# A change to a kernel

A Trainium2 kernel in Tile for eight cores. Each change is traced through the code before it is run; then its result is given, and at the end why.

## The inputs

From the reference program:

~~~python
D_MODEL = 2048
BATCH = 1
SEQ = 256
DEPTH = 1
HEAD_DIM = 64
Q_BLOCK = 128
A_GROUPS = ((128, 1), (512, 4), (2048, 16))
A_HEADS_PER_GROUP = 4
A_HEADS = A_HEADS_PER_GROUP * len(A_GROUPS)
B_HEADS = 8
B_KV_HEADS = 2
B_WINDOW = 128
C_HEADS = 12
C_KV_HEADS = 2
CMP_BLOCK = 32
CMP_STRIDE = 16
CMP_HIDDEN = 256
SLC_BLOCK = 64
SLC_TOPK = 16
C_WINDOW = 512
N_BRANCHES = 3
D_FF = 5632
RMS_EPS = 1e-6
NEG_INF = -1e30
A_OUT = A_HEADS_PER_GROUP * HEAD_DIM
B_OUT = B_HEADS * HEAD_DIM
C_OUT = C_HEADS * HEAD_DIM
A_QKV_COLS = 3 * A_HEADS * HEAD_DIM
B_Q_COLS = B_HEADS * HEAD_DIM
B_KV_COLS = 2 * B_KV_HEADS * HEAD_DIM
C_Q_COLS = C_HEADS * HEAD_DIM
C_KV_COLS = 6 * C_KV_HEADS * HEAD_DIM
C_GATE_COLS = 3 * C_HEADS
GATE_COLS = N_BRANCHES * D_MODEL
IN_COLS = A_QKV_COLS + B_Q_COLS + B_KV_COLS + C_Q_COLS + C_KV_COLS + C_GATE_COLS + GATE_COLS
kernel_name = 'hybrid_dilated_sink_nsa_macaron'
_drawn_inputs = setup_float32
def setup_float32(seed: int = 0) -> dict:
    key = jax.random.key(0)
    ks = jax.random.split(key, 18)
    f32 = jnp.float32
    def dense(k, shape, fan_in):
        return jax.random.normal(k, shape, f32) * (fan_in ** -0.5)
    def gain(k, shape):
        return 1.0 + 0.05 * jax.random.normal(k, shape, f32)
    return {
        'x': jax.random.normal(ks[0], (BATCH, SEQ, D_MODEL), f32),
        'ffn1_norm': gain(ks[1], (DEPTH, D_MODEL)),
        'ffn1_w_gu': dense(ks[2], (DEPTH, D_MODEL, 2 * D_FF), D_MODEL),
        'ffn1_w_down': dense(ks[3], (DEPTH, D_FF, D_MODEL), D_FF),
        'mix_norm': gain(ks[4], (DEPTH, D_MODEL)),
        'w_in': dense(ks[5], (DEPTH, D_MODEL, IN_COLS), D_MODEL),
        'qk_gain': gain(ks[6], (DEPTH, 3, 2, HEAD_DIM)),
        'sinks': 0.5 * jax.random.normal(ks[7], (DEPTH, B_HEADS), f32),
        'cmp_pos': 0.02 * jax.random.normal(ks[8], (DEPTH, 2, CMP_BLOCK, HEAD_DIM), f32),
        'cmp_w1': dense(ks[9], (DEPTH, 2, CMP_BLOCK * HEAD_DIM, CMP_HIDDEN), CMP_BLOCK * HEAD_DIM),
        'cmp_w2': dense(ks[10], (DEPTH, 2, CMP_HIDDEN, HEAD_DIM), CMP_HIDDEN),
        'w_branch_a': dense(ks[11], (DEPTH, A_OUT, D_MODEL), A_OUT),
        'w_branch_b': dense(ks[12], (DEPTH, B_OUT, D_MODEL), B_OUT),
        'w_branch_c': dense(ks[13], (DEPTH, C_OUT, D_MODEL), C_OUT),
        'w_out': dense(ks[14], (DEPTH, D_MODEL, D_MODEL), D_MODEL),
        'ffn2_norm': gain(ks[15], (DEPTH, D_MODEL)),
        'ffn2_w_gu': dense(ks[16], (DEPTH, D_MODEL, 2 * D_FF), D_MODEL),
        'ffn2_w_down': dense(ks[17], (DEPTH, D_FF, D_MODEL), D_FF),
    }
def setup_float32(seed=0):
    import zlib
    import numpy as np
    out = dict(_drawn_inputs(seed))
    spreads = {}
    factors = {'qk_gain': 3.224, 'sinks': 33.146, 'cmp_pos': 8.0, 'ffn2_norm': 2.906}
    for name, (base, spread) in spreads.items():
        noise = np.random.default_rng([zlib.crc32(name.encode()), seed]).standard_normal(out[name].shape)
        drawn = base * np.exp(spread * noise) if base else spread * noise
        out[name] = __import__('jax').numpy.asarray(drawn.astype(out[name].dtype))
    for name, factor in factors.items():
        out[name] = (out[name] * factor).astype(out[name].dtype)
    return out
def setup_inputs():
    return {k: jnp.asarray(v).astype(jnp.bfloat16) for k, v in setup_float32(0).items()}
~~~

## The kernel

This version passes the check below. Parts that the changes do not touch are left out, as marked.

~~~python
import numpy as np
from concourse import bass, mybir
BF = mybir.dt.bfloat16
F32 = mybir.dt.float32
AF = mybir.ActivationFunctionType
OP = mybir.AluOpType
AX = mybir.AxisListType
RG = [list(range(8))]
ALL = ("core_a", "core_b", "hbm")
EPS = 1e-6
NEG = -1e30
def input_shard_spec():
# ... lines 13 to 21 left out
def _tables():
# ... lines 23 to 86 left out
    for r in range(8):
        for i in range(9):
# ... lines 89 to 91 left out
            fv[r, 64 * h : 64 * h + 64, b] = flag[u] * EPS + (1 - flag[u])
    fl[:, :, 5:11] = fv * EPS
# ... lines 94 to 108 left out
def run_plan(ops, slots, free_at, pool):
    kids = {o["name"]: [] for o in ops}
    for o in ops:
        for d in o["deps"]:
            kids[d].append(o)
    rank = {}
    def height(o):
        if o["name"] not in rank:
            rank[o["name"]] = o["dur"] + max([HOP + height(k) for k in kids[o["name"]]], default=0.0)
        return rank[o["name"]]
    for o in ops:
        height(o)
    free_at, slots = dict(free_at), {k: list(v) for k, v in slots.items()}
    done, where, left, order = {}, {}, list(ops), []
    while left:
        best = None
        for o in left:
            if any(d not in done for d in o["deps"]):
                continue
            pools = [p for p in o["alloc"] if slots[p]]
            if o["alloc"] and not pools:
                continue
            for e in o["eng"]:
                t = max(free_at[e], o["at"])
                for d in o["deps"]:
                    t = max(t, done[d] + (HOP if where[d] != e else 0.0))
# ... lines 135 to 141 stand in the diff
        _, o, e, t, p = best
        left.remove(o)
        if p:
            slots[p].remove(min(slots[p]))
            pool[o["name"]] = p
        done[o["name"]] = free_at[e] = t + o["dur"]
        where[o["name"]] = e
        for f in o["free"]:
            slots[pool[f]].append(t + o["dur"])
        order.append((t, len(order), o, e, p))
    for _, _, o, e, p in sorted(order, key=lambda v: v[:2]):
        o["fn"](e, p)
def kernel(tc, ins, outs):
# ... lines 155 to 169 left out
    pair = pid // 2
# ... lines 171 to 173 left out
    V, S, T, G, Y = nc.vector, nc.scalar, nc.tensor, nc.gpsimd, nc.sync
    ds = bass.ds
    E = mybir.EngineType
    def after(dma, ins_):
        tc.add_manual_dep(
            dma.ins,
            ins_.ins.name,
            mybir.DependencyInfo(mybir.DependencyClass.Sync, mybir.DependencyReason.DATA),
            reason="pace of the loads",
        )
    with (
        tc.sbuf_pool(name="sb", bufs=1) as sb,
        tc.sbuf_pool(name="ov", bufs=1) as ov,
        tc.sbuf_pool(name="wk", bufs=2) as wk,
        tc.psum_pool(name="acc", bufs=6) as accp,
        tc.psum_pool(name="aux", bufs=2) as auxp,
        tc.manual_schedule(engines={E.PE, E.Activation, E.SP, E.DVE}),
    ):
        def acc():
            return accp.tile([128, 2, 256], F32, name="acc", tag="acc")
        def aux(shape=(128, 512), dt=F32):
            return auxp.tile(list(shape), dt, name="aux", tag="aux")
# ... lines 196 to 201 left out
        S.dma_start(out=idb[:], in_=d_id[:, :])
        S.dma_start(out=gall[:], in_=ins["ffn1_norm"][0].rearrange("(k p) -> k p", p=128))
# ... lines 204 to 222 left out
        def load_down(name, wd):
            for kb in KB:
                n = kn(kb)
                yield Y.dma_start(out=wd[0:n, kb, :], in_=ins[name][0, kb * 128 : kb * 128 + n, :])
# ... lines 227 to 242 left out
        identf = sb.tile([128, 128], F32, name="identf")
        G.dma_start(out=identf[:], in_=d_idf[:, :])
# ... lines 245 to 253 left out
        G.dma_start(out=rows[0:1, 0:64], in_=qkg[5:6, :])
        G.dma_start(out=rows[0:1, 64:72], in_=ins["sinks"][:, :])
        posr = sb.tile([32, 128], BF, name="posr")
        G.dma_start(out=posr[:], in_=ins["cmp_pos"][0].rearrange("v (j t) d -> (v j) (t d)", t=2))
        fl = sb.tile([128, 12], F32, name="fl")
        G.dma_start(out=fl[:], in_=d_fl[ds(pid, 1), :, :].rearrange("a p f -> (a p) f"))
        fbt = sb.tile([32, 768], BF, name="fbt", tag="PT1")
        G.dma_start(out=fbt[:], in_=d_fb[ds(pid, 1), :, :].rearrange("a p f -> (a p) f"))
        oh = sb.tile([14, 5], BF, name="oh")
        G.dma_start(out=oh[:], in_=d_oneh[ds(pid, 1), :, :].rearrange("a p f -> (a p) f"))
        gb = sb.tile([14, 128], BF, name="gb")
        G.dma_start(out=gb[:], in_=d_gb[:, :])
        G.dma_start(out=gb[0:6, 0:64], in_=qkg)
        G.dma_start(out=gb[7:13, 64:128], in_=qkg)
        tok = sb.tile([128, 17], F32, name="tok")
        G.dma_start(out=tok[:], in_=d_tok[ds(hq, 1), :, :].rearrange("a p f -> (a p) f"))
        sl = sb.tile([128, 3], F32, name="sl")
        G.dma_start(out=sl[:], in_=d_sl[ds(pair, 1), :, :].rearrange("a p f -> (a p) f"))
        maskt = sb.tile([128, 5, 256], BF, name="maskt")
        G.dma_start(out=maskt[:], in_=d_mask[ds(hq, 1), :, :].rearrange("a p f -> (a p) f"))
        cw2 = sb.tile([128, 2, 2, 64], BF, name="cw2")
        G.dma_start(out=cw2[:], in_=ins["cmp_w2"][0].rearrange("v (h p) d -> p v h d", p=128))
        onesf = sb.tile([128, 128], F32, name="onesf")
        V.memset(onesf[:], 1.0)
        mhalf = sb.tile([128, 2], F32, name="mhalf")
# ... lines 279 to 291 left out
        for q in range(4):
# ... lines 293 to 297 left out
            for kk in range(4):
                k = 4 * q + kk
                if kk % 2 == 0:
                    V.tensor_scalar(xg[:, k, :], pt[:, kk, :], g1[:, k : k + 1], None, op0=OP.mult)
                else:
                    S.activation(xg[:, k, :], pt[:, kk, :], AF.Copy, scale=g1[:, k : k + 1])
        ss1 = sb.tile([128, 2], F32, name="ss1")
        junk = sb.tile([128, 2048], BF, name="junk", tag="z0")
        for h in range(2):
            S.activation(junk[:], x_sb[:, h, :], AF.Square, accum_out=ss1[:, h : h + 1])
        def rstd_parts(ss, name):
            ms = sb.tile([128, 2], F32, name=name + "_ms")
            G.tensor_scalar(ms[:], ss, 1.0 / 2048, EPS, op0=OP.mult, op1=OP.add)
            rs = sb.tile([128, 2], F32, name=name + "_rs")
            G.tensor_tensor(rs[:], ms[:], mhalf[:, 0:2], op=OP.pow)
            return ms, rs
        def row_bcast(src, name, tag, bufs):
            dg = wk.tile([128, 2, 128], F32, name="dg", tag="dg")
            for h in range(2):
                V.tensor_scalar(dg[:, h, :], identf[:], src[:, h : h + 1], None, op0=OP.mult)
            pb = aux((128, 256))
            T.matmul(pb[:], lhsT=onesf[:], rhs=dg[:].rearrange("p a b -> p (a b)"), start=True, stop=True)
            bc = sb.tile([128, 256], F32, name=name + "_bc", tag=tag, bufs=bufs)
            V.tensor_copy(bc[:], pb[:])
            return bc
        def gate_up(rhs, ss, rname, wk_, name, ksplit, mid=None):
            hid = sb.tile([128, 6, 256], BF, name=name + "_hid", tag="hid")
            accs = [acc() for _ in range(6)]
            def mm(i, n):
                r = rhs(n)
                if i < 5:
                    T.matmul(accs[i][:, 0, :], lhsT=wk_(n)[:, i * 128 : (i + 1) * 128], rhs=r, start=(n == 0), stop=False)
                    T.matmul(accs[i][:, 1, :], lhsT=wk_(n)[:, 768 + i * 128 : 768 + (i + 1) * 128], rhs=r, start=False, stop=(n == 15))
                else:
                    T.matmul(accs[i][:, 0, :], lhsT=wk_(n)[:, 640:768], rhs=r, start=(n == 0), stop=(n == 15))
            for n in range(ksplit):
                for i in range(6):
                    mm(i, n)
                if mid and n in mid:
                    mid[n]()
            rb = row_bcast(rstd_parts(ss, rname)[1], rname, "rbc", 1)
            held = []
            for i in (5, 0, 1, 2, 3, 4):
                for n in range(ksplit, 16):
                    mm(i, n)
                a = accs[i]
                P = 128 if i < 5 else 64
                gs = wk.tile([128, 256], F32, name="gs", tag="gs")
                si = wk.tile([128, 256], BF, name="si", tag="si")
                us = wk.tile([128, 256], BF, name="us", tag="us")
                up = a[:, 1, :] if i < 5 else a[64:128, 0, :]
                V.tensor_tensor(gs[0:P], a[0:P, 0, :], rb[0:P, :], op=OP.mult)
                S.activation(si[0:P], gs[0:P], AF.Silu)
                V.tensor_tensor(us[0:P], up, rb[0:P, :] if i < 5 else rb[64:128, :], op=OP.mult)
                if held:
                    V.tensor_tensor(*held[0], op=OP.mult)
                held = [(hid[0:P, i, :], si[0:P], us[0:P])]
            V.tensor_tensor(*held[0], op=OP.mult)
            return hid
        def evac(dst, src, i):
            if i % 2 == 0:
                return V.tensor_copy(dst, src)
            return S.activation(dst, src, AF.Copy)
# ... lines 361 to 366 stand in the diff
        def constants():
            for b in range(5):
                V.tensor_scalar(bls[:, b, :], blk, fl[:, b : b + 1], None, op0=OP.mult)
            prow = aux((128, 72))
            T.matmul(prow[:], lhsT=one1[:], rhs=rows[:], start=True, stop=True)
            ppos = aux((128, 32), BF)
# ... lines 373 to 378 stand in the diff
                V.tensor_scalar(bcmp[:, j, :], tok[:, 0:15], sl[:, j : j + 1], None, op0=OP.mult)
        hid = gate_up(lambda n: xg[:, n, :], ss1[:], "r1", lambda n: wgu1[:, n, :], "f1", 12, mid={10: constants})
        cw1 = sb.tile([128, 2, 16, 256], BF, name="cw1", tag="xall")
        def load_cw1(v, h):
            w = ins["cmp_w1"][0, v].rearrange("(j p) h -> p j h", p=128)
# ... lines 384 to 387 left out
        xres = sb.tile([128, 2, 256], F32, name="xres", tag="xres")
        pr = aux((128, 2, 256), BF)
# ... lines 390 to 392 left out
        V.tensor_copy(xres[:], pr[:])
        xrg = sb.tile([128, 2, 256], F32, name="xrg", tag="xrg")
        hg = sb.tile([128, 2], F32, name="hg")
        V.tensor_scalar(hg[:], g2[:, 1, :], 0.5, None, op0=OP.mult)
        for s in range(2):
            V.tensor_scalar(xrg[:, s, :], xres[:, s, :], g2[:, 0, s : s + 1], None, op0=OP.mult)
        ys = [sb.tile([128, 8, 256], BF, name=f"f1_y{s}", tag=f"y{s}") for s in range(2)]
        def dn(a, q, m, kbs, first, last):
            for j, kb in enumerate(kbs):
                n = kn(kb)
                T.matmul(a[:, q, :], lhsT=wd1[0:n, kb, m * 128 : (m + 1) * 128], rhs=hid[0:n, kb, :], start=(first and j == 0), stop=(last and j == len(kbs) - 1))
        def dn_pair(s, r):
            a = acc()
            for q in range(2):
                dn(a, q, 8 * s + r + q, KB, q == 0, q == 1)
            return evac(ys[s][:, r : r + 2, :], a[:], r // 2)
        a4 = [acc() for _ in range(4)]
# ... lines 410 to 413 left out
        for k, a in enumerate(a4):
            yev = evac(ys[0][:, 2 * k : 2 * k + 2, :], a[:], k)
        def keep_warm(n):
            w = aux()
            for _ in range(n):
                T.matmul(w[:], lhsT=ident, rhs=idb2[:], start=True, stop=True)
        def reduce8(z, width=256):
            a = aux((128, 256))
# ... lines 422 to 424 left out
        def send_x(a, gcol, residg, resid, xdst, c, s, nm):
            snd = sb.tile([128, 256], BF, name=f"{nm}_s{s}", tag=f"s{s}")
            V.scalar_tensor_tensor(snd[:], a, gcol, residg[:, s, :], op0=OP.mult, op1=OP.add)
            V.scalar_tensor_tensor(xdst[:, s, :], a, c, resid[:, s, :], op0=OP.mult, op1=OP.add)
            sq = wk.tile([128, 256], BF, name="sq", tag="sq")
            i = V.tensor_tensor(sq[:], xdst[:, s, :], xdst[:, s, :], op=OP.mult)
            return snd, sq, i
        def send_stats(sqs, nm):
            ps = aux((128, 2))
            for h in range(2):
                for s in range(2):
                    T.matmul(ps[:, h : h + 1], lhsT=sqs[s][:, h * 128 : (h + 1) * 128], rhs=onesb[:, 0:1], start=(s == 0), stop=(s == 1))
            sst = sb.tile([128, 2], F32, name=nm + "_sst")
            V.tensor_copy(sst[:], ps[:])
            return sst
        def send_stat_rows(sqs):
            ps = aux((4, 256))
            for s in range(2):
                T.matmul(ps[:], lhsT=onesb[:, 0:4], rhs=sqs[s][:], start=(s == 0), stop=(s == 1))
            hi = sb.tile([4, 256], BF, name="st_hi")
            V.tensor_copy(hi[:], ps[:])
            sst = sb.tile([4, 256], BF, name="st_row")
            i = V.scalar_tensor_tensor(sst[:], ps[:], fl[0:4, 11:12], hi[:], op0=OP.mult, op1=OP.subtract)
            return sst, i
        def es_pair(nm, tg):
# ... lines 450 to 459 stand in the diff
        str_ = sb.tile([32, 256], BF, name="str")
        rhs = rhs_of(es)
        x1 = sb.tile([128, 2, 256], F32, name="x1")
        qs = sb.tile([128, 5, 256], BF, name="qs")
        acq = []
        A2A = "R p S f -> S p R f"
        AG = "R p f -> S p R f"
# ... lines 467 to 471 left out
        with tc.collective(replica_groups=RG, shared_outs=[zs[0][:], zs[1][:], es[0][:], es[1][:], str_[:]], sems=5) as cc:
            n_ = cc.remote_dma_broadcast_einops(zs[0][:], ys[0][:], remote_sem=cc.sems[0], rearrange=A2A)
            cc.wait_inc(cc.sems[0], n_, acquire=[zs[0][:]])
            dn_pair(1, 0)
            for j in range(4):
                d = load_wq(1, j)
                if j == 0:
                    after(d, yev)
# ... lines 480 to 483 left out
            snd, sqa, sqi = send_x(a[:], g2[:, 0, 0:1], xrg, xres, x1, 1.0, 0, "m")
            after(load_cw1(0, 1), sqi)
            n_ = cc.remote_dma_broadcast_einops(es[0][:], snd[:], remote_sem=cc.sems[1], repeat=AG)
            cc.wait_inc(cc.sems[1], n_, acquire=[es[0][:]])
            dn_pair(1, 4)
            ev = dn_pair(1, 6)
            after(load_cw1(1, 0), ev)
            load_cw1(1, 1)
            n_ = cc.remote_dma_broadcast_einops(zs[1][:], ys[1][:], remote_sem=cc.sems[2], rearrange=A2A)
            cc.wait_inc(cc.sems[2], n_, acquire=[zs[1][:]])
            acq += [acc() for _ in range(5)]
# ... lines 495 to 498 left out
            snd, sqb, sqi = send_x(a[:], g2[:, 0, 1:2], xrg, xres, x1, 1.0, 1, "m")
            n_ = cc.remote_dma_broadcast_einops(es[1][:], snd[:], remote_sem=cc.sems[3], repeat=AG)
            cc.wait_inc(cc.sems[3], n_, acquire=[es[1][:]])
# ... lines 502 to 504 left out
            sst, ssti = send_stat_rows((sqa, sqb))
            n_ = cc.remote_dma_broadcast_einops(str_[:], sst[:], remote_sem=cc.sems[4], repeat="R p f -> S (R p) f")
            cc.wait_inc(cc.sems[4], n_, acquire=[str_[:]])
            after(load_wg(1, 0), ssti)
# ... lines 509 to 512 left out
        S.preload_act_table_set("natural_log_exp_and_others")
        gn = sb.tile([128, 5], F32, name="gn")
        pg = aux((128, 5))
# ... lines 516 to 533 left out
        with tc.collective(replica_groups=RG, shared_outs=[E2[0:64]], sems=1) as cc:
# ... lines 535 to 558 left out
            def send_units(b):
                for h in range(2 if b < 4 else 1):
                    incs.append(cc.remote_dma_broadcast_einops(E2v[:, :, 2 * b + h], qs[64 * h : 64 * h + 64, b], remote_sem=cc.sems[0], repeat=AG))
# ... lines 562 to 592 left out
            cc.wait_inc(cc.sems[0], sum(incs), acquire=[E2[0:64]])
# ... lines 594 to 600 left out
        cg = sb.tile([128, 9], F32, name="cg")
# ... lines 602 to 623 left out
        wgu2 = [sb.tile([128, 8, 1408], BF, name=f"wgu2{s}", tag=f"R2{s}") for s in range(2)]
        def load_gu2_strip(s):
            return Y.dma_start(out=wgu2[s][:, :, 704:768], in_=w2_d[s][:, :, ds(pid * 704 + (5632 + 640), 64)])
        def load_gu2(s, j):
            ks = slice(2 * j, 2 * j + 2)
            d = Y.dma_start(out=wgu2[s][:, ks, 0:704], in_=w2_d[s][:, ks, ds(pid * 704, 704)])
            Y.dma_start(out=wgu2[s][:, ks, 768:1408], in_=w2_d[s][:, ks, ds(pid * 704 + 5632, 640)])
            return d
# ... lines 632 to 665 left out
        osb = sb.tile([128, 3, 128], BF, name="osb")
# ... lines 667 to 674 left out
        def v_transposes(h):
            pv = aux((128, 6, 64), BF)
            for i, u in enumerate(VU):
                T.transpose(pv[:, i, :], E2[0:64, ds(u, 1), h * 128 : (h + 1) * 128].rearrange("p a f -> p (a f)"), ident[0:64, 0:64])
            S.activation(vt[:, h], pv[:], AF.Copy)
        def t3_copies(v):
            for par in range(2):
                srcv = E2[0:64, ds(grp + (60 + 2 * v), 1), :].rearrange("p a (n j t) -> p (a t) j n", j=8, t=2)
                S.activation(T3[64 * par : 64 * par + 64, v, 0:8, 0:15], srcv[:, par, :, 0:15], AF.Copy)
                G.tensor_copy(T3[64 * par : 64 * par + 64, v, 8:16, 0:15], srcv[:, par, :, 1:16])
        def diag(k, c):
            if k < 3:
                V.tensor_scalar(dgs[:, k, :], ident, cf[:, c : c + 1], None, op0=OP.mult)
            else:
                g = cg3[:, (k - 3) // 2, 1 + (k - 3) % 2 : 2 + (k - 3) % 2]
                V.tensor_scalar(dgs[:, k, :], ident, cf[:, c : c + 1], g, op0=OP.mult, op1=OP.mult)
        def transposed(i0, n, dk, e):
            tp = aux((128, n, 2, 128))
# ... lines 693 to 695 left out
            evac(PTs(i0, n), tp[:], e)
        def pv_mm(o, i, vi, first, last):
            for h in range(2):
                T.matmul(o, lhsT=vt[:, h, vi, :], rhs=PTs(i, 1)[:, 0, h, :], start=(first and h == 0), stop=(last and h == 1))
        def exp_c(j):
            for i in (2 * j, 2 * j + 1):
                S.activation(Ps(5 + i), sps[5 + i], AF.Exp, bias=nmx[:, 4 + i : 5 + i], accum_out=den[:, 4 + i : 5 + i])
        def max_c(j):
            V.tensor_reduce(nmx[:, 4 + 2 * j : 6 + 2 * j], gps[5 + 2 * j][:], axis=AX.X, op=OP.max, negate=True)
        def coef_c(j):
            c2 = slice(4 + 2 * j, 6 + 2 * j)
            V.reciprocal(cf[:, c2], den[:, c2])
            for i in range(2):
                diag(3 + 2 * j + i, 4 + 2 * j + i)
        ops = []
        def bank(p, shape=(128, 512), dt=F32):
            return (accp if p == "acc" else auxp).tile(list(shape), dt, name=p, tag=p)
        def op(name, eng, dur, deps, fn, alloc=(), free=(), low=0, at=0.0):
            ops.append(dict(name=name, eng=eng, dur=dur, deps=deps.split(), fn=fn, alloc=alloc, free=free, low=low, at=at))
        R_ = {}
        BIG = (0, 2, 3, 5, 7, 9)
        gnum = {g: groups[i] for i, g in enumerate(BIG)}
        for g in BIG:
            n = len(gnum[g][0])
            op(f"mask{g}", "P", 0.13 * n, "", lambda e, p, g=g: mask_mm(*gnum[g]), alloc=("acc",))
            op(f"score{g}", "P", 0.13 * n, f"mask{g}", lambda e, p, g=g: score_mm(gnum[g][0]), at=E2T)
        op("mx0", "V", 0.6, "score0", lambda e, p: V.tensor_reduce(nmx[:, 0:1], gps[0][:], axis=AX.XY, op=OP.max, negate=True))
        op("mx2", "V", 0.33, "score2", lambda e, p: V.tensor_reduce(nmx[:, 1:2], sps[2], axis=AX.X, op=OP.max, negate=True))
        op("mxA", "V", 0.07, "mx0 mx2", lambda e, p: V.tensor_tensor(nmx[:, 0:1], nmx[:, 0:1], nmx[:, 1:2], op=OP.min))
        op("exA0", "A", 0.66, "mxA", lambda e, p: S.activation(Ps(0, 2), gps[0][:], AF.Exp, bias=nmx[:, 0:1], accum_out=den[:, 0:1]), free=("mask0",))
        op("exA2", "A", 0.45, "mxA", lambda e, p: S.activation(Ps(2), sps[2], AF.Exp, bias=nmx[:, 0:1], accum_out=den[:, 1:2]), free=("mask2",))
        def den_a(e, p):
# ... lines 728 to 734 stand in the diff
            V.tensor_tensor(es2[:], nmx[:, 2:4], sink[:], op=OP.add)
        def ex_b(e, p):
            for j in range(2):
                S.activation(Ps(3 + j), sps[3 + j], AF.Exp, bias=nmx[:, 2 + j : 3 + j], accum_out=den[:, 2 + j : 3 + j])
            S.activation(es2[:], es2[:], AF.Exp)
        def den_b(e, p):
            V.tensor_tensor(den[:, 2:4], den[:, 2:4], es2[:], op=OP.add)
# ... lines 742 to 754 stand in the diff
                for i in range(n):
                    for h in range(2):
                        T.matmul(tp[:, i, h, :], lhsT=Ps(i0 + i)[:, h * 128 : (h + 1) * 128], rhs=dgs[:, dk[i], :], start=True, stop=True)
                R_[key] = tp
            return f
        def tev(key, i0, n):
            return lambda e, p: evac(PTs(i0, n), R_[key][:], 0 if e == "V" else 1)
        TG = {"A0": (0, 2, (0, 0), "exA0 cfA"), "A2": (2, 1, (0,), "exA2 cfA"), "B": (3, 2, (1, 2), "cfB")}
        TG.update({f"C{j}": (5 + 2 * j, 2, (3 + 2 * j, 4 + 2 * j), f"cfC{j}") for j in range(3)})
        for key, (i0, n, dk, dep) in TG.items():
            op("t" + key, "P", 0.15 * n, dep, tmm(key, i0, n, dk), alloc=("aux", "acc"))
            op("e" + key, "VA", 0.28 * n, "t" + key, tev(key, i0, n), free=("t" + key,))
        def vtr(h):
            def f(e, p):
                pv = bank(p, (128, 6, 64), BF)
                for i, u in enumerate(VU):
                    T.transpose(pv[:, i, :], E2[0:64, ds(u, 1), h * 128 : (h + 1) * 128].rearrange("p a f -> p (a f)"), ident[0:64, 0:64])
                R_["v", h] = pv
            return f
        for h in range(2):
            op(f"vt{h}", "P", 0.33, "", vtr(h), alloc=("aux", "acc"), at=E2T)
            op(f"ve{h}", "VA", 0.38, f"vt{h}", lambda e, p, h=h: evac(vt[:, h], R_["v", h][:], 0 if e == "V" else 1), free=(f"vt{h}",))
        for v in range(2):
            for par in range(2):
                srcv = E2[0:64, ds(grp + (60 + 2 * v), 1), :].rearrange("p a (n j t) -> p (a t) j n", j=8, t=2)
                dst = T3[64 * par : 64 * par + 64, v]
                op(f"t3a{v}{par}", "VA", 0.2, "", lambda e, p, d=dst, q=srcv, z=par: evac(d[:, 0:8, 0:15], q[:, z, :, 0:15], 0 if e == "V" else 1), at=E2T)
                op(f"t3b{v}{par}", "G", 0.35, "", lambda e, p, d=dst, q=srcv, z=par: G.tensor_copy(d[:, 8:16, 0:15], q[:, z, :, 1:16]), at=E2T)
        pcs = sb.tile([128, 4], F32, name="pcs")
        ch = sb.tile([128, 4, 15], F32, name="ch")
        cth2 = sb.tile([128, 4, 15], F32, name="cth2")
        chb = sb.tile([128, 4, 15], BF, name="chb")
        ckv = sb.tile([16, 64], F32, name="ckv")
        csq = sb.tile([16, 64], F32, name="csq")
        cst = sb.tile([16, 2], F32, name="cst")
        crs = sb.tile([16, 1], F32, name="crs")
        vc = sb.tile([16, 64], BF, name="vc")
        kc = sb.tile([16, 64], BF, name="kc")
        kct = sb.tile([64, 16], BF, name="kct")
        sc = sb.tile([128, 3, 15], F32, name="sc")
        mc3 = sb.tile([128, 3], F32, name="mc3")
        dc3 = sb.tile([128, 3], F32, name="dc3")
# ... lines 797 to 802 stand in the diff
            def f(e, p):
                if v == 0:
                    R_["pc"] = bank(p, (128, 4, 16))
                for hh in range(2):
                    for j in range(16):
                        T.matmul(R_["pc"][:, 2 * v + hh, :], lhsT=cw1[:, v, j, hh * 128 : (hh + 1) * 128], rhs=T3[:, v, j, :], start=(j == 0), stop=(j == 15))
            return f
        def hidden(e, p):
            V.tensor_copy(pcs[:], R_["pc"][:, :, 15])
            V.tensor_tensor(ch[:], R_["pc"][:, :, 0:15], bc3(pcs[:], 4), op=OP.add)
        def mlp2(e, p):
            pkv = R_["pkv"] = bank(p, (16, 2, 64))
            for v in range(2):
# ... lines 816 to 823 stand in the diff
        def cscore(e, p):
            pcc = R_["pcc"] = bank(p, (128, 3, 16))
            for j in range(3):
                T.matmul(pcc[:, j, 0:15], lhsT=qap(pair * 3 + (48 + j), 64), rhs=kct[:, 0:15], start=True, stop=True)
        def cmax(e, p):
            V.tensor_tensor(sc[:], R_["pcc"][:, :, 0:15], bcmp[:], op=OP.add)
            V.tensor_reduce(mc3[:], sc[:], axis=AX.X, op=OP.max)
            V.tensor_tensor(sc[:], sc[:], bc3(mc3[:], 3), op=OP.subtract)
        def cnorm(e, p):
            V.tensor_reduce(dc3[:], sc[:], axis=AX.X, op=OP.add)
            V.reciprocal(dc3[:], dc3[:])
            V.scalar_tensor_tensor(dc3[:], dc3[:], tok[:, 16:17], cg3[:, :, 0], op0=OP.mult, op1=OP.mult)
            V.tensor_tensor(pcb[:, :, 0:15], sc[:], bc3(dc3[:], 3), op=OP.mult)
        def ctr(e, p):
            tpc = R_["tpc"] = bank(p, (16, 3, 128), BF)
            for j in range(3):
# ... lines 840 to 860 stand in the diff
            R_["pgt"] = bank(p, (128, 36))
            T.transpose(R_["pgt"][:], cgl[64:100, :], identf[64:100, 64:100])
# ... lines 863 to 893 stand in the diff
            op(f"g{k}_{n}", "P", 0.27, prev, lambda e, p, k=k, n=n: gpair(k, (n,)), alloc=("acc",) if k and n == 0 else (), low=1 + (i >= 14), at=E2T + GT[n // 8][k])
            prev = f"g{k}_{n}"
        for k in range(3):
            for d in range(2):
                def g_v(e, p, k=k, d=d):
                    gs = R_["gs", k, d] = wk.tile([128, 256], F32, name="gs", tag="gs")
# ... lines 900 to 918 stand in the diff
                dsl = slice(dblk * 128, (dblk + 1) * 128)
                ab, ac, aa = acc(), acc(), acc()
                for p in range(4):
                    T.matmul(ab[:, 0, :], lhsT=wB[:, p, dsl], rhs=eo(0, p), start=(p == 0), stop=(p == 3))
                for p in range(4):
# ... lines 924 to 926 left out
                for p in range(4):
                    T.matmul(ac[:, 0, :], lhsT=wAC[64:128, p, dsl], rhs=eo(2, p, 64, 128), start=False, stop=(p == 3))
                tb = wk.tile([128, 3, 256], F32, name="tb", tag="tb", bufs=1)
                V.scalar_tensor_tensor(tb[:, 0, :], th[:, 3 * dblk + 1, :], 1.0, ab[:, 0, :], op0=OP.add, op1=OP.mult)
                V.scalar_tensor_tensor(tb[:, 2, :], th[:, 3 * dblk, :], 1.0, aa[:, 0, :], op0=OP.add, op1=OP.mult)
# ... lines 932 to 940 stand in the diff
                    T.matmul(ao[s][:, 0, :], lhsT=wo[:, 2 * r + dblk, s * 128 : (s + 1) * 128], rhs=MG[dblk][:, r, :], start=(dblk == 0 and r == 0), stop=(dblk == 1 and r == 7))
            omm(0, 0)
            omm(1, 0)
            sqs = []
            for s in range(2):
# ... lines 946 to 971 stand in the diff
        def d2(a, q, m, kbs, first, last):
            for j, kb in enumerate(kbs):
                n = kn(kb)
                T.matmul(a[:, q, :], lhsT=wd2[0:n, kb, m * 128 : (m + 1) * 128], rhs=hid[0:n, kb, :], start=(first and j == 0), stop=(last and j == len(kbs) - 1))
        def d2_pair(s, r):
            a = acc()
            for q in range(2):
                d2(a, q, 8 * s + r + q, KB, q == 0, q == 1)
            if s == 1 and r == 6:
                V.tensor_copy(yp[s][:, r, :], a[:, 0, :])
                S.activation(yp[s][:, r + 1, :], a[:, 1, :], AF.Copy)
            else:
                evac(yp[s][:, r : r + 2, :], a[:], r // 2)
        with tc.collective(replica_groups=RG, shared_outs=[t_[:] for t_ in zp + fp], sems=6) as cc:
            def send_y(s):
                n_ = cc.remote_dma_broadcast_einops(zp[s][:], yp[s][:], remote_sem=cc.sems[s], rearrange=A2A)
                cc.wait_inc(cc.sems[s], n_, acquire=[zp[s][:]])
            def finish(s):
                for h in range(2):
                    a = aux((128, 128))
# ... lines 992 to 994 left out
                    V.tensor_tensor(fo[:], a[:], x2t[:, h, s, :], op=OP.add)
                    n_ = cc.remote_dma_broadcast_einops(fp[s][:, h], fo[:], remote_sem=cc.sems[2 + 2 * s + h], repeat=AG)
                    cc.wait_inc(cc.sems[2 + 2 * s + h], n_, acquire=[fp[s][:, h]])
            a4 = [acc() for _ in range(4)]
# ... lines 999 to 1002 left out
            for k, a in enumerate(a4):
                evac(yp[0][:, 2 * k : 2 * k + 2, :], a[:], k)
# ... lines 1005 to 1011 left out
            keep_warm(8)
            finish(1)
        for s in range(2):
            for h in range(2):
                o_d = out[0, h * 128 : (h + 1) * 128, s * 1024 : (s + 1) * 1024]
                (Y if h == 0 else S).dma_start(out=o_d, in_=fp[s][:, h].rearrange("p r f -> p (r f)"))
~~~

## The check

Each version is built for the chip and then run in the instruction-level simulator with its race detector on. The run must end, and the outputs must be finite and agree with the reference within bounds. A version can fail by a data race, a semaphore race, a deadlock, NaN or inf, wrong values, a read of memory that it has not written, or a refusal by the build. The simulator fills memory that was never written with NaN and refuses most reads of bytes that still belong to an earlier tile. Tile gives a tile its slot at its first write; tiles of one tag take their slots in the order in which the code first writes them, while other ready work may be reordered; a deadlock over slots is found when the kernel is built. The race detector takes semaphore waits and drains, with what follows from them, as order. Queue order serves between TensorE's matmuls and transposes, except in the row-tile case below; on another engine it does not order a compute instruction's write after an earlier compute instruction's read, whatever the distance. It also counts as data races, when nothing orders them, two engines on one PSUM bank and 32-partition quadrant, reads included; two matmuls from different row tiles of one tiling mode into one bank and quadrant; and two Pool instructions in which different Q7 cores both read or both write the same 16 partitions, the cores being counted from each operand's start partition. A wait on an engine's compute instruction covers its earlier compute instructions. Most reads of SBUF or PSUM bytes last written under another tensor's name are refused, padding included.

## Change 1, to the kernel above

~~~diff
--- before.py
+++ after.py
@@ -135,7 +135,7 @@
                 p = min(pools, key=lambda q: min(slots[q])) if pools else None
                 if p:
                     t = max(t, min(slots[p]) + HOP)
-                key = (round(t + (0.05 + 0.1 * o["low"] if o["low"] else 0.0), 2), o["low"], -rank[o["name"]])
+                key = t + (0.15 + 0.1 * o["low"] if o["low"] else -0.08 * rank[o["name"]])
                 if best is None or key < best[0]:
                     best = (key, o, e, t, p)
         assert best is not None
@@ -361,6 +361,7 @@
         kgb = sb.tile([128, 72], F32, name="kgb")
         sink = sb.tile([128, 2], F32, name="sink")
         nsink = sb.tile([128, 2], F32, name="nsink")
+        kg8 = sb.tile([16, 64], F32, name="kg8")
         bcmp = sb.tile([128, 3, 15], F32, name="bcmp")
         T3 = sb.tile([128, 2, 16, 16], BF, name="T3")
         bls = sb.tile([128, 5, 128], BF, name="bls", tag="dgs")
@@ -373,6 +374,7 @@
             T.transpose(ppos[:], posr[:], ident[0:32, 0:32])
             V.tensor_copy(kgb[:], prow[:])
             V.tensor_copy(T3[:, :, :, 15].rearrange("p v j -> p (v j)"), ppos[:])
+            V.tensor_scalar(kg8[:], kgb[0:16, 0:64], 8.0, None, op0=OP.mult)
             V.tensor_copy(sink[:], kgb[:, ds(pair * 2 + 64, 2)])
             V.tensor_scalar(nsink[:], sink[:], -1.0, None, op0=OP.mult)
             for j in range(3):
@@ -450,10 +452,8 @@
             return [sb.tile([128, 8, 256], BF, name=f"{nm}_e{s}", tag=f"{tg}{s}") for s in range(2)]
         def rhs_of(es):
             return lambda n: es[n // 8][:, n % 8, :]
-        def stats_of(es, nm):
-            ss = sb.tile([128, 2], F32, name=nm + "_ss")
-            i = V.tensor_reduce(ss[:], es[2][:].rearrange("p r h -> p h r"), axis=AX.X, op=OP.add)
-            return ss, i
+        def stats_of(es, nm, ss):
+            return V.tensor_reduce(ss[:], es[2][:].rearrange("p r h -> p h r"), axis=AX.X, op=OP.add)
         E2 = ov.tile([68, 72, 256], BF, name="E2", offset=0)
         zs = [sb.tile([128, 8, 256], BF, name=f"f1_z{s}", tag=f"z{s}") for s in range(2)]
         es = es_pair("m", "e")
@@ -728,7 +728,7 @@
             V.tensor_tensor(den[:, 0:1], den[:, 0:1], den[:, 1:2], op=OP.add)
             V.reciprocal(cf[:, 0:1], den[:, 0:1])
             diag(0, 0)
-        op("cfA", "V", 0.45, "exA0 exA2", den_a)
+        op("cfA", "V", 0.55, "exA0 exA2", den_a)
         def mx_b(e, p):
             V.tensor_reduce(nmx[:, 2:4], gps[3][:], axis=AX.X, op=OP.max, negate=True)
             V.tensor_tensor(nmx[:, 2:4], nmx[:, 2:4], nsink[:], op=OP.min)
@@ -742,13 +742,13 @@
             V.reciprocal(cf[:, 2:4], den[:, 2:4])
             diag(1, 2)
             diag(2, 3)
-        op("mxB", "V", 0.8, "score3", mx_b)
+        op("mxB", "V", 0.95, "score3", mx_b)
         op("exB", "A", 1.0, "mxB", ex_b, free=("mask3",))
-        op("cfB", "V", 0.6, "exB", den_b)
+        op("cfB", "V", 0.7, "exB", den_b)
         for j in range(3):
             op(f"mxC{j}", "V", 0.6, f"score{5 + 2 * j}", lambda e, p, j=j: max_c(j))
             op(f"exC{j}", "A", 0.9, f"mxC{j}", lambda e, p, j=j: exp_c(j), free=(f"mask{5 + 2 * j}",))
-            op(f"cfC{j}", "V", 0.55, f"exC{j} cg", lambda e, p, j=j: coef_c(j))
+            op(f"cfC{j}", "V", 0.7, f"exC{j} cg", lambda e, p, j=j: coef_c(j))
         def tmm(key, i0, n, dk):
             def f(e, p):
                 tp = bank(p, (128, n, 2, 128))
@@ -797,6 +797,7 @@
         pcb = sb.tile([128, 3, 16], BF, name="pcb")
         pct = sb.tile([16, 3, 128], BF, name="pct")
         cth = sb.tile([128, 36], F32, name="cth")
+        osc = wk.tile([128, 2, 128], F32, name="osc", tag="mc", bufs=1)
         def bc3(t, n):
             return t.rearrange("p (a o) -> p a o", o=1).to_broadcast([128, n, 15])
         def mlp(v):
@@ -816,8 +817,7 @@
                 for hh in range(2):
                     T.matmul(pkv[0:15, v, :], lhsT=chb[:, 2 * v + hh, :], rhs=cw2[:, v, hh, :], start=(hh == 0), stop=(hh == 1))
         def rms_c(e, p):
-            G.tensor_scalar(cst[0:15, 1:2], cst[0:15, 0:1], 1.0 / 64, EPS, op0=OP.mult, op1=OP.add)
-            G.tensor_tensor(crs[0:15], cst[0:15, 1:2], mhalf[0:15, 0:1], op=OP.pow)
+            G.tensor_scalar(crs[0:15], cst[0:15, 0:1], 64 * EPS, -0.5, op0=OP.add, op1=OP.pow)
         def ktr(e, p):
             R_["pkt"] = bank(p, (64, 16), BF)
             T.transpose(R_["pkt"][:, 0:15], kc[0:15], ident[0:15, 0:15])
@@ -840,21 +840,21 @@
                 T.transpose(tpc[0:15, j, :], pcb[:, j, 0:15], ident)
         op("mlp0", "P", 0.8, "t3a00 t3a01 t3b00 t3b01", mlp(0), alloc=("aux", "acc"))
         op("mlp1", "P", 0.8, "mlp0 t3a10 t3a11 t3b10 t3b11", mlp(1))
-        op("hidden", "V", 0.35, "mlp1", hidden, free=("mlp0",))
+        op("hidden", "V", 0.4, "mlp1", hidden, free=("mlp0",))
         op("htanh", "A", 0.14, "hidden", lambda e, p: S.activation(cth2[:], ch[:], AF.Tanh, scale=0.5))
         op("hmul", "V", 0.13, "htanh", lambda e, p: V.scalar_tensor_tensor(chb[:], cth2[:], 1.0, ch[:], op0=OP.add, op1=OP.mult))
         op("mlp2", "P", 0.14, "hmul", mlp2, alloc=("aux", "acc"))
         op("ckv", "V", 0.13, "mlp2", lambda e, p: V.tensor_scalar(ckv[0:15], R_["pkv"][0:15, 0, :], 0.5, None, op0=OP.mult))
         op("csq", "A", 0.24, "ckv", lambda e, p: S.activation(csq[0:15], ckv[0:15], AF.Square, accum_out=cst[0:15, 0:1]))
         op("vc", "V", 0.13, "ckv", lambda e, p: V.tensor_scalar(vc[0:15], R_["pkv"][0:15, 1, :], 0.5, None, op0=OP.mult), free=("mlp2",))
-        op("rms", "G", 0.95, "csq", rms_c)
-        op("kc", "V", 0.2, "rms", lambda e, p: V.scalar_tensor_tensor(kc[0:15], ckv[0:15], crs[0:15], kgb[0:15, 0:64], op0=OP.mult, op1=OP.mult))
+        op("rms", "G", 0.6, "csq", rms_c)
+        op("kc", "V", 0.2, "rms", lambda e, p: V.scalar_tensor_tensor(kc[0:15], ckv[0:15], crs[0:15], kg8[0:15], op0=OP.mult, op1=OP.mult))
         op("ktr", "P", 0.07, "kc", ktr, alloc=("aux", "acc"))
         op("kct", "V", 0.07, "ktr", lambda e, p: V.tensor_copy(kct[:, 0:15], R_["pkt"][:, 0:15]), free=("ktr",))
         op("csc", "P", 0.1, "kct", cscore, alloc=("aux", "acc"))
-        op("cmax", "V", 0.5, "csc", cmax, free=("csc",))
+        op("cmax", "V", 0.65, "csc", cmax, free=("csc",))
         op("cexp", "A", 0.13, "cmax", lambda e, p: S.activation(sc[:], sc[:], AF.Exp))
-        op("cnorm", "V", 0.7, "cexp cg", cnorm)
+        op("cnorm", "V", 0.9, "cexp cg", cnorm)
         op("ctr", "P", 0.18, "cnorm", ctr, alloc=("aux", "acc"))
         op("pct", "VA", 0.38, "ctr", lambda e, p: evac(pct[0:15], R_["tpc"][0:15], 0 if e == "V" else 1), free=("ctr",))
         def cgt_(e, p):
@@ -863,31 +863,41 @@
         op("cgT", "P", 0.2, "", cgt_, alloc=("aux", "acc"), at=E2T - 0.5)
         op("cgh", "A", 0.1, "cgT", lambda e, p: S.activation(cth[:], R_["pgt"][:], AF.Tanh, scale=0.5), free=("cgT",))
         op("cg", "V", 0.07, "cgh", lambda e, p: V.tensor_scalar(cg[:], cth[:, ds(pair * 9, 9)], 0.5, 0.5, op0=OP.mult, op1=OP.add))
-        def out_bank(e, p):
-            if "op" not in R_:
-                R_["op"] = acc()[:].rearrange("p a f -> p (a f)")[:, 0:384].rearrange("p (b f) -> p b f", b=3)
-            return R_["op"]
         def pv_b(e, p):
-            o = out_bank(e, p)
+            o = R_["ob"] = bank(p, (128, 128))
             for j in range(2):
-                pv_mm(o[64 * j : 64 * j + 64, 0, :], 3 + j, 3, True, True)
+                pv_mm(o[64 * j : 64 * j + 64, :], 3 + j, 3, True, True)
         def pv_a(e, p):
-            o = out_bank(e, p)
+            o = R_["oa"] = bank(p, (128, 2, 128))
             for g in range(3):
-                pv_mm(o[0:64, 2, :], g, g, g == 0, g == 2)
+                pv_mm(o[0:64, 1, :], g, g, g == 0, g == 2)
         def pv_c(j):
             def f(e, p):
-                o = R_["op"][0:64, 1, :] if j == 0 else R_["op"][64:128, j, :]
+                o = R_["oa"][0:64, 0, :] if j == 0 else R_["oa"][64:128, j - 1, :]
                 for i in range(2):
-                    pv_mm(o, 5 + 2 * j + i, 4 + i, i == 0, False)
-                T.matmul(o, lhsT=vc[0:15, :], rhs=pct[0:15, j, :], start=False, stop=True)
+                    pv_mm(o, 5 + 2 * j + i, 4 + i, i == 0, i == 1)
             return f
+        def pv_cc(e, p):
+            R_["oc"] = bank(p, (128, 2, 128))
+            for j in range(3):
+                o = R_["oc"][0:64, 0, :] if j == 0 else R_["oc"][64:128, j - 1, :]
+                T.matmul(o, lhsT=vc[0:15, :], rhs=pct[0:15, j, :], start=True, stop=True)
+        def send_b(e, p):
+            evac(osb[:, 0, :], R_["ob"][:], 0 if e == "V" else 1)
+            R_["n0"] = cc.remote_dma_broadcast_einops(EO[:, 0], osb[:, 0, :], remote_sem=cc.sems[0], repeat=AG)
+        def send_ac(e, p):
+            V.tensor_tensor(osb[:, 1, :], R_["oc"][:, 0, :], osc[:, 0, :], op=OP.add)
+            R_["oend"] = V.tensor_tensor(osb[64:128, 2, :], R_["oc"][64:128, 1, :], osc[64:128, 1, :], op=OP.add)
+            R_["n1"] = cc.remote_dma_broadcast_einops(EO[:, 1:3], osb[:, 1:3, :], remote_sem=cc.sems[1], repeat="R p b f -> S p b R f")
+        op("pvB", "P", 0.3, "eB ve0 ve1", pv_b, alloc=("acc",))
         op("pvA", "P", 0.45, "eA0 eA2 ve0 ve1", pv_a, alloc=("acc",))
-        op("pvB", "P", 0.3, "pvA eB", pv_b)
         for j in range(3):
-            op(f"pvC{j}", "P", 0.35, f"pvB eC{j} vc pct", pv_c(j))
-        op("ob", "VA", 0.16, "pvB", lambda e, p: evac(osb[:, 0, :], R_["op"][:, 0, :], 0 if e == "V" else 1))
-        op("oc", "V", 0.33, "pvC0 pvC1 pvC2", lambda e, p: R_.__setitem__("oend", V.tensor_copy(osb[:, 1:3, :], R_["op"][:, 1:3, :])), free=("pvA",))
+            op(f"pvC{j}", "P", 0.3, f"pvA eC{j}", pv_c(j))
+        op("pvCC", "P", 0.2, "vc pct", pv_cc, alloc=("acc", "aux"))
+        op("ob", "VA", 0.18, "pvB", send_b, free=("pvB",))
+        op("osc", "VA", 0.25, "pvC0 pvC1 pvC2", lambda e, p: evac(osc[:], R_["oa"][:], 0 if e == "V" else 1))
+        op("oa", "VA", 0.16, "pvC0 pvC1 pvC2", lambda e, p: evac(osb[0:64, 2, :], R_["oa"][0:64, 1, :], 0 if e == "V" else 1), free=("pvA",))
+        op("oc", "V", 0.45, "pvCC osc oa", send_ac, free=("pvCC",))
         chain = [(0, n) for n in range(2, 16)] + [(k, n) for k in (1, 2) for n in range(8)] + [(k, n) for k in (1, 2) for n in range(8, 16)]
         prev = ""
         for i, (k, n) in enumerate(chain):
@@ -900,19 +910,19 @@
                     V.tensor_tensor(gs[:], ag[k][:, d, :], rb2[:], op=OP.mult)
                 op(f"gv{k}{d}", "V", 0.36, f"g{k}_15" + (f" gv{k}0" if d else ""), g_v, free=(f"g{k}_0",) if d else (), low=3)
                 op(f"ga{k}{d}", "A", 0.33, f"gv{k}{d}", lambda e, p, k=k, d=d: S.activation(th[:, 3 * d + k, :], R_["gs", k, d][:], AF.Tanh, scale=0.5), low=3)
-        run_plan(ops, {"acc": [0.0, 0.0, 0.0, 1.4, 2.8], "aux": [0.5, 0.5]}, {"P": 0.0, "A": 3.2, "V": 2.8, "G": 2.0}, {"g0_0": "acc"})
+        EO = ov.tile([128, 3, 8, 128], BF, name="EO", offset=36864)
+        with tc.collective(replica_groups=RG, shared_outs=[EO[:]], sems=2) as cc:
+            run_plan(ops, {"acc": [0.0, 0.0, 0.0, 1.4, 2.8], "aux": [0.5, 0.5]}, {"P": 0.0, "A": 3.2, "V": 2.8, "G": 2.0}, {"g0_0": "acc"})
+            cc.wait_inc(cc.sems[0], R_["n0"], acquire=[EO[:, 0]])
+            cc.wait_inc(cc.sems[1], R_["n1"], acquire=[EO[:, 1:3]])
         oend = R_["oend"]
         after(load_gu2(0, 1), oend)
-        S.preload_act_table_set("silu_and_others")
-        EO = ov.tile([128, 3, 8, 128], BF, name="EO", offset=36864)
         MG = [sb.tile([128, 8, 256], BF, name=f"MG{d}", tag=f"y{d}") for d in range(2)]
         fs = es_pair("n", "z") + [sb.tile([128, 8, 2], F32, name="n_st")]
         rhs2 = rhs_of(fs)
         x2 = sb.tile([128, 2, 256], F32, name="x2")
         mg = sb.tile([128, 2, 256], BF, name="mg")
-        with tc.collective(replica_groups=RG, shared_outs=[EO[:], MG[0][:], MG[1][:], fs[0][:], fs[1][:], fs[2][:]], sems=6) as cc:
-            n_ = cc.remote_dma_broadcast_einops(EO[:], osb[:], remote_sem=cc.sems[0], repeat="R p b f -> S p b R f")
-            cc.wait_inc(cc.sems[0], n_, acquire=[EO[:]])
+        with tc.collective(replica_groups=RG, shared_outs=[MG[0][:], MG[1][:], fs[0][:], fs[1][:], fs[2][:]], sems=5) as cc:
             def eo(b, p, lo=0, hi=128):
                 return EO[lo:hi, b, 2 * p : 2 * p + 2, :].rearrange("p r f -> p (r f)")
             for dblk in range(2):
@@ -932,9 +942,11 @@
                 V.tensor_tensor(tb[:, 0, :], tb[:, 0, :], tb[:, 2, :], op=OP.add)
                 V.scalar_tensor_tensor(tb[:, 1, :], th[:, 3 * dblk + 2, :], 1.0, ac[:, 0, :], op0=OP.add, op1=OP.mult)
                 mgi = V.tensor_tensor(mg[:, dblk, :], tb[:, 0, :], tb[:, 1, :], op=OP.add)
-                after(load_gu2(0, 2 + dblk), mgi)
-                n_ = cc.remote_dma_broadcast_einops(MG[dblk][:], mg[:, dblk, :], remote_sem=cc.sems[1 + dblk], repeat=AG)
-                cc.wait_inc(cc.sems[1 + dblk], n_, acquire=[MG[dblk][:]])
+                if dblk == 1:
+                    after(load_gu2(0, 2), mgi)
+                n_ = cc.remote_dma_broadcast_einops(MG[dblk][:], mg[:, dblk, :], remote_sem=cc.sems[dblk], repeat=AG)
+                cc.wait_inc(cc.sems[dblk], n_, acquire=[MG[dblk][:]])
+            S.preload_act_table_set("silu_and_others")
             ao = [acc(), acc()]
             def omm(s, dblk):
                 for r in range(8):
@@ -946,26 +958,31 @@
                 omm(s, 1)
                 snd, sq, _ = send_x(ao[s][:, 0, :], hg[:, s : s + 1], x1g, x1, x2, 0.5, s, "n")
                 sqs.append(sq)
-                n_ = cc.remote_dma_broadcast_einops(fs[s][:], snd[:], remote_sem=cc.sems[3 + s], repeat=AG)
-                cc.wait_inc(cc.sems[3 + s], n_, acquire=[fs[s][:]])
-            sst = send_stats(sqs, "n")
-            keep_warm(7)
-            n_ = cc.remote_dma_broadcast_einops(fs[2][:], sst[:], remote_sem=cc.sems[5], repeat=AG)
-            cc.wait_inc(cc.sems[5], n_, acquire=[fs[2][:]])
-        ss3, ssi = stats_of(fs, "n")
-        after(load_gu2_strip(1), ssi)
-        for j in range(4):
-            load_gu2(1, j)
-        wd2 = sb.tile([128, 6, 2048], BF, name="wd2", tag="wd")
-        list(load_down("ffn2_w_down", wd2))
-        x2t = sb.tile([128, 2, 2, 128], F32, name="x2t", tag="xres")
-        def x2_transposed():
-            pxt = aux((128, 2, 2, 128))
-            for h in range(2):
-                for s in range(2):
-                    T.transpose(pxt[:, h, s, :], x2[:, s, h * 128 : (h + 1) * 128], identf[:])
-            V.tensor_copy(x2t[:], pxt[:])
-        hid = gate_up(rhs2, ss3[:], "r3", lambda n: wgu2[n // 8][:, n % 8, :], "f2", 12, mid={10: x2_transposed})
+                n_ = cc.remote_dma_broadcast_einops(fs[s][:], snd[:], remote_sem=cc.sems[2 + s], repeat=AG)
+                cc.wait_inc(cc.sems[2 + s], n_, acquire=[fs[s][:]])
+            keep_warm(3)
+            x2t = sb.tile([128, 2, 2, 128], F32, name="x2t", tag="xres")
+            wd2 = sb.tile([128, 6, 2048], BF, name="wd2", tag="wd")
+            def stats_out():
+                sst = send_stats(sqs, "n")
+                n_ = cc.remote_dma_broadcast_einops(fs[2][:], sst[:], remote_sem=cc.sems[4], repeat=AG)
+                cc.wait_inc(cc.sems[4], n_, acquire=[fs[2][:]])
+            def stats_in():
+                i = stats_of(fs, "n", ss3)
+                after(load_gu2(0, 3), i)
+                load_gu2_strip(1)
+                for j in range(4):
+                    load_gu2(1, j)
+                list(load_down("ffn2_w_down", wd2))
+            def x2_transposed():
+                pxt = aux((128, 2, 2, 128))
+                for h in range(2):
+                    for s in range(2):
+                        T.transpose(pxt[:, h, s, :], x2[:, s, h * 128 : (h + 1) * 128], identf[:])
+                V.tensor_copy(x2t[:], pxt[:])
+            ss3 = sb.tile([128, 2], F32, name="n_ss")
+            mid = {0: stats_out, 3: stats_in, 10: x2_transposed}
+            hid = gate_up(rhs2, ss3[:], "r3", lambda n: wgu2[n // 8][:, n % 8, :], "f2", 12, mid=mid)
         yp = [sb.tile([128, 8, 256], BF, name=f"f2_y{s}", tag=f"y{s}") for s in range(2)]
         zp = [sb.tile([128, 8, 256], BF, name=f"f2_z{s}", tag=f"e{s}") for s in range(2)]
         fp = [sb.tile([128, 2, 8, 128], BF, name=f"FO{s}", tag=f"z{s}") for s in range(2)]
~~~

### Trace

1. Hunks in order.
- `run_plan`: the key becomes a float instead of a tuple.
- `kg8` [16,64] F32 is added and written in `constants`.
- `stats_of` writes a tile passed to it.
- Durations change.
- `osc` (pool `wk`, tag `mc`) is added.
- `rms_c` becomes one Pool op, and `kc` reads `kg8`.
- The single out bank becomes `ob`, `oa` and `oc`, with new ops and two sends.
- `EO` and a 2-semaphore collective wrap `run_plan`; the next collective drops from 6 semaphores to 5.
- The loads and the table preload move.
- Stats send, stats receive and the last weight loads move into `gate_up` through `mid`.

2. `run_plan`. Can a float key break the emission order? An op is only considered when every `d` is in `done`, and `t = max(t, done[d] + ...)`. Sorting by `t` therefore keeps producers first, since durations are positive. Per engine, `free_at[e]` grows. The slot taken is `min(slots[p])` and `t` is at least that plus HOP, so the freeing op is emitted earlier. The key only changes preference.

3. Can the plan run out of slots (`assert best is not None`)? There are five acc and two aux slots, plus g0's. Masks are freed by exps, which allocate nothing. The t, vt, mlp, ktr, csc, ctr and cgT banks are freed by evacuations that allocate nothing. pvB is freed by `ob`. pvA and pvCC stay held until `oa` and `oc`, which need the tC ops; those accept aux or acc. g1_0 and g2_0 hold two acc until chains that allocate nothing end. Even with pvCC in one aux slot, the other serves tC. Progress remains.

4. `kg8`: `V.tensor_scalar(kg8[:], kgb[0:16, 0:64], 8.0, ...)` follows `V.tensor_copy(kgb[:], prow[:])`, which fills all 72 columns. All 16 rows are written and 15 are read. The algebra: 1/sqrt(s/64+e) = 8/sqrt(s+64e); the code has `64 * EPS`, add, pow -0.5, then times 8 in the gain. It is equal. `cst[0:15, 0:1]` comes from csq's `accum_out`.

5. Is `G.tensor_scalar(..., op0=OP.add, op1=OP.pow)` legal? Both operands are SBUF F32. The code already runs pow on this engine in `tensor_tensor` and two-op `tensor_scalar` with immediates. The Trainium skill does not say whether the combination is refused; this leaves a small residue.

6. pv_b: tile [128,128]; j=0 writes partitions 0:64, j=1 writes 64:128, each with start at h=0 and stop at h=1. The groups use different quadrants and complete one after another. `ob` reads all 128 rows, all written.

7. pv_a and pv_c share `oa` [128,2,128]: A in [0:64,1], C0 in [0:64,0], C1 in [64:128,0], C2 in [64:128,1]. Does a start in C0 damage A? The Trainium skill's page on PSUM says a first matmul clears bits over its bank and quadrants but not the data. A is finished by then (`pvC` depends on `pvA`), so its data stays. C1 closes before C2 starts or the reverse, since each is one op. Start is i==0,h==0; stop is i==1,h==1: four matmuls accumulate.

8. pv_cc: K=15 matmuls, all from row tile 0, into a fresh bank; [0:64,0], [64:128,0] and [64:128,1] are written and [0:64,1] is not. Does anything read the missing quarter? `send_ac` reads `R_["oc"][:, 0, :]` and `R_["oc"][64:128, 1, :]` only. `osc` copies all of `oa`, where all four quarters are written. Closed.

9. osb contents: block 0 from `ob`; block 1 = C0 over C1, with compressed parts added; block 2 rows 0:64 from op `oa`, rows 64:128 from the second add. The layout matches the old block 2 (A over C2) and block 1. Each add has one PSUM input. `oc` depends on `osc` and `oa`, so the send sees all of it.

10. `osc` and `oa` may run on V and A together and both read bank `oa`. Is that a bank conflict? Tile's same-bank tracking serializes two engines within one tensor, so a wait stands between them.

11. Op `oa` frees pvA though `osc` may read it later. Could a PE op take the slot first and block? Both become ready on the same deps, and `osc` has the longer duration and so the higher rank, hence a lower key at equal times. Late allocators (g1_0, g2_0, possibly pvCC) prefer the earliest-freed slots, and Tile releases only after the last accessor. A cycle would need PE to wait on `osc` while `osc` stands behind work needing later PE ops; nothing printed forms one.

12. Sends. `cc` and `EO` are looked up at call time inside the `with`, so the new collective is used. `EO[:, 0]` is [128,8,128] from [128,128] under AG; `EO[:, 1:3]` is [128,2,8,128] from [128,2,128] under "R p b f -> S p b R f". Semaphores 0 and 1 each carry one broadcast and are waited for their own counts. Both waits acquire all of EO before the branch matmuls.

13. EO now lives during the plan. E2 occupies 72*256*2 = 36864 bytes from offset 0, and EO covers 36864 to 43008. E2 reads in the plan do not meet it. Other tiles of `ov` are in lines left out.

14. `osc` shares tag `mc` with whatever the left-out lines hold there; the printed lines show no other user. It needs 1024 bytes.

15. Next collective: indices `dblk` 0-1, `2 + s` 2-3, and 4, with `sems=5`. The fit is exact. The silu preload now follows the tanh ops and precedes `gate_up`'s Silu.

16. Loads. `load_gu2(0, 2)` (k 4,5) is issued before `gate_up`; `load_gu2(0, 3)` (k 6,7) is issued in `mid[3]`, before n=6 in code. Strip 1 and all of half 1 are issued there too, before n=8. `wd2` precedes `d2`. Chunk 0 and strip 0 are in lines left out, as before.

17. Stats. `mid[0]` runs `send_stats` on PE and broadcasts; the wait on semaphore 4 acquires `fs[2]`; `mid[3]` reduces into `ss3`; `rstd_parts(ss)` reads it only after n=11. Does PE at n=6, waiting for a load paced by the reduce, close a cycle? The reduce needs peers' stats, and each peer sends after its n=0. No. The sq tiles, two of two slots, stay live until then with no third. PSUM: gate_up takes all six acc, and the mids use aux only; `ao` was read by `send_x` beforehand.

18. Weighing: nothing printed fails. The riskiest new access is the pair of reads of bank `oa` with its early planned free; Tile's same-bank serialization and release after the last accessor close it. Residues are the Pool add-pow form and the unseen users of `mc` and `ov`. The forecast is that the version passes.

Verdict before the run: it passes the check (chance of passing: 76 in 100).

### Result

The version was refused by the build.

~~~text
AssertionError: tensor_scalar on nc.gpsimd: op0=add and op1=pow must each be one of bypass, add, subtract, mult, max, min, is_equal, is_gt, is_ge, is_le, is_lt, the Pool engine's TENSOR_SCALAR op set (neuron-cc: NCC_IXCG966 "Instruction engine check failed (Pool)"; a bit-vector op pair is a Vector-engine-only form there, NCC_IBIR766). not_equal and the bit-vector ops run on nc.vector.tensor_scalar; divide, pow, mod and abs_max on neither engine's tensor_scalar
~~~

## Trying a fix

The message refuses a `tensor_scalar` on `nc.gpsimd` with `op0=add` and `op1=pow`: the Pool list it prints holds add but not pow, and it rules pow out of `tensor_scalar` on the Vector engine too. The only printed call of that form is the new line in `rms_c`, which folds the two old Pool instructions into one. Step 5 asked about the form but left it as a residue. The other printed pow, in `rstd_parts`, is a `tensor_tensor` with `mhalf`, as `rms_c` had before. A repair can add `64 * EPS` by a permitted pair and raise to the power by `tensor_tensor`. Doing both in `rms_c` keeps `kg8`, its factor 8 and the changed `kc`: the first result is s + 64e, whose power -0.5 times 8 is 1/sqrt(s/64 + e).

~~~diff
--- before.py
+++ after.py
@@ -818,5 +818,6 @@
                     T.matmul(pkv[0:15, v, :], lhsT=chb[:, 2 * v + hh, :], rhs=cw2[:, v, hh, :], start=(hh == 0), stop=(hh == 1))
         def rms_c(e, p):
-            G.tensor_scalar(crs[0:15], cst[0:15, 0:1], 64 * EPS, -0.5, op0=OP.add, op1=OP.pow)
+            G.tensor_scalar(cst[0:15, 1:2], cst[0:15, 0:1], 1.0, 64 * EPS, op0=OP.mult, op1=OP.add)
+            G.tensor_tensor(crs[0:15], cst[0:15, 1:2], mhalf[0:15, 0:1], op=OP.pow)
         def ktr(e, p):
             R_["pkt"] = bank(p, (64, 16), BF)
~~~

Mult with add is on the printed list, and the `tensor_tensor` pow is the form that passed before the change. `cst` has the second column, and both instructions start at partition 0, so no new space or core mapping arises. The planned 0.6 for `rms` now covers two instructions, which affects only preference and order in the plan. The larger risk is a fault hidden behind the refusal: `EO` over left-out `ov` tiles, `osc` in tag `mc`, or a slot cycle in the new plan. Chance of passing: 70 in 100.

The patched version passed the check.

The run confirms that the permitted pair followed by the `tensor_tensor` pow builds and agrees with the reference; the patched version was not run on a chip. The patch removes the refused form and touches no other line. It gives up the merging of the two Pool instructions but keeps `kg8`. The planned duration of `rms` stays 0.6, although the kernel before the change gave its two instructions 0.95; that number could be put back.

## Why change 1 failed

An instruction form has its own set of ops, and a `tensor_scalar` on the Pool engine must take both of its ops from that set; the rule comes from the build's message. Before the change these lines were protected by the split: the immediates went through `tensor_scalar` with permitted ops, and the exponent came as a tensor, `mhalf`, through `tensor_tensor`.

On a chip. The build refuses this version, so no program exists and nothing reaches a chip.

The trace in hindsight. Step 5 met the deciding line and judged it wrongly. It said that the code "already runs pow on this engine in `tensor_tensor` and two-op `tensor_scalar` with immediates". Those are two separate facts: before the change, `pow` is printed only as the op of `G.tensor_tensor`, and the printed two-op `G.tensor_scalar` calls use `op0=OP.mult, op1=OP.add`.

The split is visible twice, in `rstd_parts` and in the removed `rms_c` lines. Each spends a second Pool instruction and uses `mhalf` as an exponent tensor where an immediate would have been simpler. That was evidence of a limit, though not proof; the list itself comes from the message. The step called the matter "a small residue", and step 18 then said that "nothing printed fails", which is false of this line, and forecast a pass.

The algebra in step 4 holds, and the patched version still rests on it.

To carry over. When a change writes a new `tensor_scalar` on the Pool engine, for instance by fusing two instructions into one, check each op against that instruction form's own list: that `tensor_tensor` accepts an op on the same engine does not show that `tensor_scalar` does, and `pow` is refused in `tensor_scalar` on the Pool and Vector engines alike.
